# A change to a kernel

A Trainium2 kernel in raw Bass. Each change is traced through the code before it is run; then its result is given, and at the end why.

## The inputs

From the reference program:

~~~python
D_MODEL = 1024
BATCH = 1
SEQ = 512
DEPTH = 1
GRID_W = 64
CTX_LEN = 256
MLA_HEADS = 8
QK_NOPE = 64
QK_ROPE = 32
QK_DIM = QK_NOPE + QK_ROPE
V_DIM = 64
Q_LORA = 384
KV_LORA = 256
ROPE_THETA = 10000.0
Q_BLOCK = 128
F_GROUPS = 4
F_GROUP_DIM = 128
D_F = F_GROUPS * F_GROUP_DIM
OFF_Q = 0
OFF_KV = OFF_Q + Q_LORA
OFF_KPE = OFF_KV + KV_LORA
OFF_F = OFF_KPE + QK_ROPE
OFF_GA = OFF_F + D_F
OFF_GB = OFF_GA + D_MODEL
N_IN = OFF_GB + D_MODEL
N_EXPERTS = 16
D_EXPERT = 512
CAPACITY_FACTOR = 2
EPS = 1e-6
LRU_HEADS = 16
LRU_HEAD_DIM = 64
D_LRU = LRU_HEADS * LRU_HEAD_DIM
SC_GROUPS = 8
SC_GROUP_DIM = 64
D_SC = SC_GROUPS * SC_GROUP_DIM
D_MIX = D_LRU + D_SC
D_IN = 2 * D_LRU + 3 * D_SC
LRU_CONV_WIDTH = 4
SC_CONV_WIDTH = 3
RG_C = 8.0
D_FF = 3 * D_MODEL
FFN_CONV_WIDTH = 3
_drawn_inputs = setup_inputs
def setup_inputs(seed=0):
    out = dict(first_inputs(seed))
    for name, value in second_inputs(seed + 1).items():
        if name != "x":
            out[name + "_2"] = value
    return out
def setup_inputs(seed=0):
    import zlib
    import numpy as np
    out = dict(_drawn_inputs(seed))
    spreads = {}
    factors = {'ctx': 5.746,
     'c_ctx': 4.001,
     'b_mod': 3.425,
     'norm1_g': 8.0,
     'q_a_norm_g': 8.0,
     'kv_a_norm_g': 8.0,
     'w_q_up': 3.367,
     'q_norm_g': 8.0,
     'k_norm_g': 8.0,
     'norm2_g': 7.982,
     'norm1_g_2': 3.651,
     'lru_ba_2': 64.0,
     'lru_bx_2': 64.0,
     'norm2_g_2': 22.408,
     'final_g_2': 7.484,
     'lru_conv_b_2': 8.0}
    for name, (base, spread) in spreads.items():
        noise = np.random.default_rng([zlib.crc32(name.encode()), seed]).standard_normal(out[name].shape)
        drawn = base * np.exp(spread * noise) if base else spread * noise
        out[name] = __import__('jax').numpy.asarray(drawn.astype(out[name].dtype))
    for name, factor in factors.items():
        out[name] = (out[name] * factor).astype(out[name].dtype)
    return out
~~~

## The kernel

This version passes the check below. Parts that the changes do not touch are left out, as marked.

~~~python
import concourse.bass as bass
from concourse import mybir
from contextlib import ExitStack
F32 = mybir.dt.float32
F32R = mybir.dt.float32r
I32 = mybir.dt.int32
U32 = mybir.dt.uint32
ALU = mybir.AluOpType
ACT = mybir.ActivationFunctionType
AX = mybir.AxisListType
P = 128
T = 512
TC = 256
TK = T + TC
D = 1024
KD = D // P
EPS = 1e-6
# ... lines 18 to 25 left out
TT = T // P
# ... lines 27 to 30 left out
PAIRS = NE // 2
# ... lines 32 to 34 left out
FF = 3072 // P
QUARTERS = 4
FQ = FF // QUARTERS
# ... lines 38 to 44 left out
B = 128
# ... lines 46 to 48 left out
FH = T // 2
HH = H // 2
QW = HH * QK
# ... lines 52 to 71 left out
        self.at = {}
    def add(self, *name):
        assert name not in self.at, name
        self.at[name] = len(self.at)
# ... lines 76 to 82 left out
        self.bank, self.freed, self.prev = [], [], []
# ... lines 84 to 117 left out
def raw_chunks():
# ... lines 119 to 123 left out
    for name, k, split in SECTIONS:
        if name == "mod_b":
            continue
# ... lines 127 to 133 left out
RAW_OF_RAW = [n for n, (s, _) in enumerate(CHUNKS) if not s]
RAW_OF_SPLIT = [n for n, (s, _) in enumerate(CHUNKS) if s]
SPLIT0 = {s: section_start(s, True) for s, _, sp in SECTIONS if sp}
RAW_N = {s: sum(k for _, k, _ in SECTIONS[:i]) for i, (s, _, _) in enumerate(SECTIONS)}
# ... lines 138 to 148 left out
def split_steps():
# ... lines 150 to 187 left out
    for q in range(QUARTERS):
        for i in range(FQ):
# ... lines 190 to 192 left out
RES2 = 2 * KD + PAIRS * KD
PRE_Q = 2 * KD + QL + KL
PRE_SC = PRE_Q + KD
PRE_FF = PRE_SC + SC + LRU
GATES_AFTER = {3: (0,), 4: (1, 2), 5: (3,), 6: (4,), 7: (5,)}
GATES_LAST = (6, 7)
X_BANKS = (3, 4, 0, 1, 6, 0, 1, 6)
R_BANKS = (2, 2, 3, 2, 2, 2, 2, 3)
# ... lines 201 to 208 stand in the diff
    s1 = SPLIT0["s1"]
    p.add("ssqx_rows", by="act", bank=6)
    p.add("ssq_x", by=("rcol_done", 1), bank=5)
    for g in range(4):
        p.add("rows", g, by="act", bank=6)
# ... lines 214 to 217 left out
    p.add("ssq_cc", by=("rcol_done", 2), bank=7)
# ... lines 219 to 228 left out
    p.add("ssq_c", by=("rcol_done", 3))
# ... lines 230 to 245 left out
    for half in range(2):
# ... lines 247 to 257 left out
    def four_o(j, bank=None):
        p.add("four_o", j, by=("resid_done", j + 1), split=blocks(s1, S1_FO[j], NF), bank=bank)
# ... lines 260 to 304 left out
    for t, half in X_TOK[2:4]:
        p.add("x_tok", t, half, by="act")
    p.add("aff_t", bank=7)
    for t, half in X_TOK[4:]:
# ... lines 309 to 334 left out
        for half in range(2):
# ... lines 336 to 360 left out
    for j in range(KD):
        p.add("mix_o", j, by=("resid_done", RES2 + j + 1), split=blocks(SPLIT0["w_out_2"], j * 12 * B, 12),
# ... lines 363 to 365 left out
    for q in range(QUARTERS):
        for i in range(FQ):
            p.add("ff_g", q, i, by=("accg_done", q * FQ + i + 1), split=blocks(w, (q * 144 + i * 16) * B, 8))
            p.add("ff_u", q, i, by=("accu_done", q * FQ + i + 1), split=blocks(w, (q * 144 + i * 16 + 8) * B, 8))
        for j in range(KD):
            p.add("ff_o", q, j, by=("resid_done", RES2 + (1 + q) * KD + j + 1), split=blocks(w, (q * 144 + 96 + j * 6) * B, 6))
    return p
PLAN = make_plan()
TILE = PLAN.tiles
# ... lines 375 to 389 left out
FFN_TILES = 2 * FQ + KD
FFN_CHUNKS = 9
def build(nc, stream, cols_d, x_d, ctx_d, router_d, wab_d, rope_d, rope_t_d, rot_d, dftc_d, ident_d, iota_d, xt_d, out):
    with ExitStack() as ctx:
        base = 16512
        def at(name, kb, shape, dt=F32):
            return nc.alloc_sbuf_tensor_at(name, shape, dt, offset=base + int(kb * 1024))
        def sem(name):
            return ctx.enter_context(nc.semaphore(name))
# ... lines 399 to 402 left out
        R = 80
        x1 = at("x1", R + 96, [P, KD, T])
# ... lines 405 to 407 left out
        ident = at("ident", R + 125.25, [P, P])
# ... lines 409 to 412 left out
        def part(off, n):
            return small[:, off:off + n]
        a1, a1c, a2 = part(0, 8), part(8, 8), part(16, 8)
        eps, csil = part(24, 1), part(32, 16)
        nc8, c8 = part(64, 8), part(72, 8)
        sp_z, sp_s, sp_s2, sp_p = part(80, 8), part(88, 8), part(96, 8), part(104, 8)
# ... lines 419 to 424 stand in the diff
        hc_lo = at("hc_lo", R + 40, [P, KD, TC], F32R)
        x0 = at("x0", R + 48, [P, KD, T])
        c0 = at("c0", R + 64, [P, KD, TC])
        sq_x0 = at("sq_x0", R + 72, [P, KD, T])
        sq_c0 = at("sq_c0", R + 88, [P, KD, TC])
        pre = at("pre", R + 96, [P, 2, T])
        mod_in = [at(f"mod_in{i}", R + kb, [P, KD, 2 * P]) for i, kb in enumerate((0, 16, 8, 24, 32, 40, 72, 80))]
# ... lines 432 to 461 left out
        four_sin = at("four_sin", R + 76, [P, 2, FH])
# ... lines 463 to 468 left out
        k_tok = [at(f"k_tok{t}", R + kb, [P, H, QK]) for t, kb in enumerate((104, 107, 110, 28, 12, 15))]
# ... lines 470 to 477 left out
        probs = [at(f"probs{k}", R + kb, [P, T]) for k, kb in enumerate((92, 94, 96, 32, 42, 44))]
# ... lines 479 to 492 left out
        sq_acc3 = at("sq_acc3", R + 88, [P, T])
        router_g = at("router_g", R + 88, [P, KD, 32])
        lg_sb = at("lg_sb", R + 90, [P, T])
        xg = at("xg", R + 32, [P, 4, D])
        tokid = at("tokid", R + 126.5 + 184 / 256, [P, TT, 2], F32R)
        ids = at("ids", R + 126.5 + 192 / 256, [P, PAIRS], U32)
        h2t = at("h2t", R + 56, [P, TT, D])
# ... lines 500 to 502 left out
        ye_hi = at("ye_hi", R + 72, [P, 2, D], F32R)
        ye_lo = at("ye_lo", R + 80, [P, 2, D], F32R)
# ... lines 505 to 537 left out
        ylru_lo = at("ylru_lo", R + 64, [P, LRU, T], F32R)
        ff_hi = at("ff_hi", R + 48, [P, FQ, T], F32R)
        ff_lo = at("ff_lo", R + 60, [P, FQ, T], F32R)
        acc_g = at("acc_g", R + 0, [P, 2, T])
        acc_u = at("acc_u", R + 4, [P, 2, T])
        ff_gl = at("ff_gl", R + 8, [P, 2, T])
# ... lines 544 to 550 stand in the diff
        psum = nc.alloc_psum_tensor("psum", [P, 8, T], F32)
        first_pre = psum[:, PLAN.bank[TILE["rows", 0]], :]
        raw_full = [sem(f"raw_full{i}") for i in range(NRAW)]
        ex_full = [sem(f"ex_full{i}") for i in range(NEX)]
        ex_used = sem("ex_used")
# ... lines 556 to 562 left out
        tile_full = sem("tile_full")
# ... lines 564 to 580 left out
        sq_done = sem("sq_done")
        sq_added = sem("sq_added")
        group_summed = sem("group_summed")
        rows_copied = sem("rows_copied")
        cols_done = sem("cols_done")
        pre_done = sem("pre_done")
        act_seq = sem("act_seq")
        dve_seq = sem("dve_seq")
# ... lines 589 to 600 left out
        resid_done = sem("resid_done")
        router_g_done = sem("router_g_done")
        rcol_done = sem("rcol_done")
# ... lines 604 to 625 left out
        v_ready = sem("v_ready")
        mult_done = sem("mult_done")
        glu_done = sem("glu_done")
        acc_done = sem("acc_done")
        accg_done = sem("accg_done")
# ... lines 631 to 636 stand in the diff
        out_done = sem("out_done")
        z_done = sem("z_done")
        gl_in = sem("gl_in")
        lru_i_done = sem("lru_i_done")
        gl_done = sem("gl_done")
        ffz_done = sem("ffz_done")
        freeing = {"act": freed_act, "dve": freed_dve, "lo_done": lo_done, "resid_done": resid_done,
# ... lines 644 to 646 left out
                   "rcol_done": rcol_done, "lru_b_done": lru_b_done}
        block = ctx.enter_context(nc.Block())
        def col(name, j=0, n=1):
            return cols[:, COLS[name] + j:COLS[name] + j + n]
        def bank(*name):
            return psum[:, PLAN.bank[TILE[name]], :]
        def full(eng, *name):
            eng.wait_ge(tile_full, TILE[name] + 1)
        @block.sync
        def _(sp):
            sp.dma_start(cols[:], cols_d).then_inc(cols_in, 16)
            def load(n, slot):
                sp.dma_start(raw[:, slot, :], stream[n, :, :]).then_inc(raw_full[slot], 16)
            for i in range(4):
                sp.dma_start(x0[:, 2 * i:2 * i + 2, :], x_d[:, 2 * i:2 * i + 2, :]).then_inc(x_in[i], 16)
            sp.dma_start(ident[:], ident_d).then_inc(ident_in, 16)
            def load_mod(i):
                sp.dma_start(mod_in[i][:], stream[len(CHUNKS) + PAIRS * EX_CHUNKS + i, :, :]
# ... lines 665 to 672 left out
            sp.wait_ge(tile_full, TILE["ssqx_rows"] + 1)
            load_mod(6)
            load_mod(7)
            sp.dma_start(c0[:], ctx_d).then_inc(ctx_in, 16)
            load(3, 3)
            sp.dma_start(dftc[:], dftc_d).then_inc(consts_in, 16)
            sp.dma_start(iota[:], iota_d).then_inc(consts_in, 16)
            sp.dma_start(router[:], router_d).then_inc(consts_in, 16)
            sp.dma_start(rotm[:], rot_d).then_inc(consts_in, 16)
            sp.dma_start(rope_cs[NOPE:QK, :, :], rope_d).then_inc(consts_in, 16)
            sp.dma_start(rope_t[:], rope_t_d).then_inc(consts_in, 16)
            def refill(n):
                split, k = CHUNKS[n - NRAW]
                if split:
                    sp.wait_ge(w_lo_done, k + 1)
                else:
                    sp.wait_ge(macc_done, k + 1)
# ... lines 690 to 692 left out
            def load_ex(m):
                sp.dma_start(ex(m), stream[len(CHUNKS) + m, :, :]).then_inc(ex_full[m % NEX], 16)
            for i, m in enumerate(EX_FIRST[:-1]):
                if i < NRAW:
                    sp.wait_ge(w_lo_done, CHUNKS[RING_EX - NRAW + i][1] + 1)
                elif i < NRAW + 2 * NHL:
                    sp.wait_ge(tile_full, LAST["split", LAST_SPLIT - NHL + (i - NRAW) // 2] + 1)
                else:
                    sp.wait_ge(tile_full, TILE["merged", KD - 1] + 1)
                load_ex(m)
            for t, half in X_TOK:
                w = slice(half * T, half * T + T)
                sp.wait_ge(freed_act, PLAN.freed_count(TILE["x_tok", t, half]))
                sp.dma_start(xt_d[t * P:(t + 1) * P, w], h2t[:, t, w]).then_inc(xt_in, 16)
            sp.wait_ge(xt_in, 16 * len(X_TOK))
            sp.wait_ge(gathered[0], 16)
            load_ex(EX_FIRST[-1])
            def load_next(n):
                sp.wait_ge(ex_used, last_in(n % NRAW) + 1)
                load(n, n % NRAW)
            for m in range(NEX, PAIRS * EX_CHUNKS):
                if m == PAIRS * EX_CHUNKS - 2:
                    load_next(RING_EX)
                sp.wait_ge(ex_used, m - NEX + 1)
                load_ex(m)
            for n in range(RING_EX + 1, RING_EX + NRAW):
# ... lines 719 to 732 stand in the diff
            nc.gpsimd.memset(ones[:], 1.0).then_inc(ones_done, 1)
            for s in range(2):
                if s == 0:
                    pool.wait_ge(w_hi_first, 1)
                else:
                    pool.wait_ge(w_hi_done, 1)
                w = slice(s * CH // 2, (s + 1) * CH // 2)
                nc.gpsimd.tensor_tensor(w_lo[:, 0, w], raw[:, 0, w], w_hi[:, 0, w].bitcast(F32), ALU.subtract)\
                    .then_inc(w_lo_first if s == 0 else w_lo_done, 1)
            def lo(c, slot, raw_slot):
# ... lines 743 to 745 left out
                if c == LAST_SPLIT + 1:
                    pool.wait_ge(lo_done, SPLITS["g", KD - 1] + 1)
                    w = slice(0, CH // 2)
                    nc.gpsimd.tensor_tensor(w_lo[:, slot, w], raw[:, raw_slot, w], w_hi[:, slot, w].bitcast(F32),
                                            ALU.subtract).then_inc(w_lo_half, 1)
                    w = slice(CH // 2, CH)
# ... lines 752 to 756 left out
            def gather_tokens():
                pool.wait_ge(xt_in, 16 * len(X_TOK))
                for i in range(PAIRS):
                    pool.wait_ge(ids_done, i + 1)
                    if i >= 4:
                        pool.wait_ge(tile_full, TILE["xe", i - 4, 1] + 1)
# ... lines 763 to 765 left out
            def add_probs(h):
                if h >= 2:
                    pool.wait_ge(tile_full, TILE["sums", h // 2 - 1] + 1)
                acc = psums[h % 2]
                for k in range(1, KT if h < H - 1 else KT - 1):
# ... lines 771 to 773 left out
                    nc.gpsimd.tensor_tensor(acc[:], probs[0][:] if k == 1 else acc[:], probs[k][:], ALU.add)\
# ... lines 775 to 783 left out
        def _(pe):
            mm = nc.tensor.matmul
            seen = [0]
            def open_tile(*name):
                t = TILE[name]
                prev = PLAN.prev[t]
                if prev is not None:
                    pe.wait_ge(freeing[PLAN.freed[prev][0]], PLAN.freed_count(prev))
                return psum[:, PLAN.bank[t], :]
            def weights(base, off, width):
# ... lines 794 to 802 left out
                elif c + 1 > seen[0]:
# ... lines 804 to 806 left out
            def mm3(o, w, x, start, stop):
                mm(o, w[0], x[0], start=start, stop=False)
                mm(o, w[0], x[1], start=False, stop=False)
                return mm(o, w[1], x[0], start=False, stop=stop)
            def done(ins):
                ins.then_inc(tile_full, 1)
# ... lines 813 to 842 left out
            def columns(o, at, src, tiles, rows=P, start=True, stop=True):
                for t in range(tiles):
                    last = mm(o[:, at + t:at + t + 1], src[:, t * P:(t + 1) * P], one[0:rows, :],
                              start=start and t == 0, stop=stop, skip_group_check=True)
                return last
# ... lines 848 to 853 left out
            def wait_rcol():
                rcols[0] += 1
                pe.wait_ge(rcol_done, rcols[0])
# ... lines 857 to 866 left out
            for j in range(KD):
                pe.wait_ge(sq_done, j // 2 + 1)
# ... lines 869 to 898 left out
            for k in range(KD):
                for i in range(QL + KL):
# ... lines 901 to 907 left out
                    if k == 5 and i == 2:
                        o = open_tile("ssqc_rows")
                        pe.wait_ge(sq_done, 5)
# ... lines 911 to 954 left out
            for g in range(NF + 1):
                if g < NF:
                    pe.wait_ge(lo_done, SPLITS["f", g] + 1)
                    for half in range(2):
                        o = open_tile("f_ch", g, half)
                        for t in range(2):
                            tok = slice((2 * half + t) * P, (2 * half + t + 1) * P)
# ... lines 962 to 981 left out
            for half in range(2):
                for t in range(TT):
                    o = open_tile("uq", half, t)
                    tok = slice(t * P, t * P + P)
# ... lines 986 to 1008 left out
            def token_rows(o, t, off):
                tok = slice(t * P, t * P + P)
# ... lines 1011 to 1077 left out
            for h in range(H):
                b = h % 2
                for k in range(KT):
# ... lines 1081 to 1084 left out
                    tok = slice(k * P, k * P + P)
# ... lines 1086 to 1105 left out
            added = [0]
            def acc_columns(acc):
                added[0] += KD - 2
                pe.wait_ge(sq_added, added[0])
                columns(psum[:, 7, :], 0, acc[:], TT, stop=False)
            def last_columns(norm, buf, slots):
                pe.wait_ge(sq_done, SQ0 + (norm + 1) * KD)
                columns(psum[:, 7, :], 0, buf[:, (KD - 2) % slots, :], TT, start=False).then_inc(cols_done, 1)
            def group_squares(b):
                for i in range(4):
                    pe.wait_ge(sq_done, SQ0 + KD + 4 * b + i + 1)
                    last = mm(psum[32 * i:32 * i + 32, 6, :], ones[:, 0:32], sq_8[:, 4 * b + i, :], start=b == 0, stop=b == 1)
                last.then_inc(group_summed, 1)
            def group_columns():
# ... lines 1120 to 1122 left out
                last.then_inc(cols_done, 1)
            def rstd_rows():
                wait_rcol()
                broadcast(psum[:, 6, :], 0, TT).then_inc(bc_full, 1)
# ... lines 1127 to 1131 left out
            def logit_rows(b):
                pe.wait_ge(resid_done, KD + 4 * b + 4)
# ... lines 1134 to 1234 left out
            for i in range(PAIRS):
# ... lines 1236 to 1263 left out
                for k in range(FE):
                    last = nc.tensor.transpose(o[:, k * P:(k + 1) * P], act_r[:, k * P:(k + 1) * P], ident[:])
# ... lines 1266 to 1280 left out
            def gates(j):
                o_r, o_i = open_tile("lru_r", j), open_tile("lru_i", j)
                pe.wait_ge(conv_done, j + 1)
                for s in range(2):
                    a, b = slice(s * HD, s * HD + HD), slice((1 - s) * HD, (1 - s) * HD + HD)
                    last_r = mm(o_r[a, :], wab[a, 0, j, :], conv_u[a, j % 3, :], start=True, stop=True)
                    if s == 1:
                        done(last_r)
                    last_i = mm(o_i[b, :], wab[a, 1, j, :], conv_u[a, j % 3, :], start=True, stop=True)
# ... lines 1290 to 1301 left out
            project_two((open_tile("lru_x", 0), open_tile("lru_x", 1)),
                        lambda i, k: weights(w2, (i * KD + k) * B, B), bx, SPLITS["g", 0], behind=sums_behind)
# ... lines 1304 to 1306 left out
            project_two((open_tile("lru_x", 2),), lambda i, k: weights(w2, (2 * KD + k) * B, B), bx, SPLITS["g", 0],
                        behind=rows_behind)
# ... lines 1309 to 1316 left out
            for j in range(SC):
                for i, name in enumerate(("sc_c", "sc_x", "sc_b")):
# ... lines 1319 to 1332 left out
            def bank_free(q, t):
                t -= 5
                if t < 0 and isinstance(q, int) and q == 0:
                    prev = PLAN.prev[FFN0 + t + 5]
                    pe.wait_ge(freeing[PLAN.freed[prev][0]], PLAN.freed_count(prev))
                elif t < 0:
                    pe.wait_ge(resid_done, q * KD + RES2 + t + KD + 1)
                elif t < 2 * FQ:
# ... lines 1341 to 1347 stand in the diff
                    if c + 1 > got[0]:
                        pe.wait_ge(w_lo_done, q * FFN_CHUNKS + ffc + c + 1)
                        got[0] = c + 1
                    return w_hi[:, (ffc + c) % NHL, o:o + B], w_lo[:, (ffc + c) % NHL, o:o + B]
                bank_free(q, 0)
                bank_free(q, 1)
                project_two((psum[:, 0, :], psum[:, 1, :]), lambda i, k: ww((i * KD + k) * B), bx, SPLITS["g2", 0])
                behind(1)
                for t in range(2, FFN_TILES):
                    if t == 2 * FQ:
                        bank_free(q, t)
                        bank_free(q, t + 1)
                        for k in range(FQ):
                            pe.wait_ge(lo_done, q * FQ + SPLITS["ff", 0, k] + 1)
                            for i in range(2):
                                last = mm3(psum[:, (t + i) % 5, :], ww((2 * FQ * KD + i * FQ + k) * B),
                                           (ff_hi[:, k, :], ff_lo[:, k, :]), k == 0, k == FQ - 1)
                                if k == FQ - 1:
                                    done(last)
# ... lines 1367 to 1372 stand in the diff
                        for k in range(KD):
                            last = mm3(o, ww((t * KD + k) * B), bx(k), k == 0, k == KD - 1)
                    else:
                        j = t - 2 * FQ
                        for k in range(FQ):
                            last = mm3(o, ww((2 * FQ * KD + j * FQ + k) * B), (ff_hi[:, k, :], ff_lo[:, k, :]),
                                       k == 0, k == FQ - 1)
                    done(last)
                    behind(t)
            def norm_behind(t):
                if t == 1:
                    acc_columns(sq_acc2)
                    last_columns(2, sq_2, 4)
                if t == 2:
                    rstd_rows()
# ... lines 1388 to 1415 stand in the diff
            A = nc.scalar.activation
            nsplit = [0]
            def split_weights(t):
                while 0 < nsplit[0] < NSPLIT and SPLIT_DUE[nsplit[0]] <= t:
                    c = nsplit[0]
                    n = RAW_OF_SPLIT[c]
                    if SPLIT_DUE[c]:
                        act.wait_ge(tile_full, SPLIT_DUE[c])
# ... lines 1424 to 1426 left out
                    A(w_hi[:, c % NHL, :], raw[:, n % NRAW, :], ACT.Copy).then_inc(w_hi_done, 1)
# ... lines 1428 to 1432 left out
            def hi(dst, src, **kw):
                A(dst, src, ACT.Identity if "bias" in kw else ACT.Copy, **kw).then_inc(hi_done, 1)
            pres = [0]
            def hi_of_pre(dst, src, **kw):
                pres[0] += 1
                act.wait_ge(pre_done, pres[0])
                hi(dst, src, **kw)
            act.wait_ge(cols_in, 16)
            A(csil, col("cond", 0, 16), ACT.Silu)
            act.wait_ge(cpad_zero, 1)
            A(cpad[:, :, 0:2], col("cond", 0, 16).rearrange("p (k c) -> p k c", c=2), ACT.Silu).then_inc(silu_done, 1)
            for i in range(4):
                act.wait_ge(x_in[i], 16)
                A(sq_x0[:, 2 * i:2 * i + 2, :], x0[:, 2 * i:2 * i + 2, :], ACT.Square).then_inc(sq_done, 1)
            def rows_copy(g):
# ... lines 1448 to 1450 left out
                A(mod_rows[:, g % 2, :], o, ACT.Copy).then_inc(freed_act, 1)
            def h_hi_part(j):
                hi_of_pre(h_hi[:, j, :], first_pre if j == 0 else pre[:, j % 2, :], bias=mod[:, j, 0:1])
            A(sum_x[:], take("ssqx_rows"), ACT.Copy).then_inc(freed_act, 1)
            for g in range(4):
                if g == 3:
                    act.wait_ge(ctx_in, 16)
                    A(sq_c0[:], c0[:], ACT.Square).then_inc(sq_done, 1)
                rows_copy(g)
                if g == 0:
                    act.wait_ge(raw_full[0], 16)
                    A(w_hi[:, 0, 0:CH // 2], raw[:, 0, 0:CH // 2], ACT.Copy).then_inc(w_hi_first, 1)
                for j in range(2 * g, 2 * g + 2):
                    h_hi_part(j)
                    if j == 0:
                        A(w_hi[:, 0, CH // 2:CH], raw[:, 0, CH // 2:CH], ACT.Copy).then_inc(w_hi_done, 1)
                        nsplit[0] += 1
            A(sum_c[:], take("ssqc_rows")[:, 0:TC], ACT.Copy).then_inc(freed_act, 1)
            for j in range(KD):
                hi_of_pre(hc_hi[:, j, :], pre[:, j % 2, 0:TC], bias=mod[:, j, 1:2])
            act.wait_ge(consts_in, 16 * 6)
            A(dftc_hi[:], dftc[:], ACT.Copy).then_inc(act_seq, 1)
            def square(dst, src):
                A(dst, src, ACT.Square).then_inc(sq_done, 1)
# ... lines 1475 to 1479 left out
            for s in range(2):
                w = slice(T, TK) if s else slice(0, T)
                A(sqk[NOPE:QK, w], take("kpe", s)[0:ROPE, 0:w.stop - w.start], ACT.Square).then_inc(act_seq, 1)
# ... lines 1483 to 1490 left out
            for g in range(NF + 1):
# ... lines 1492 to 1499 left out
                if g >= 1:
                    A(four_sin[:, g % 2, :], take("four_s", g - 1)[:, 0:FH], ACT.Copy).then_inc(freed_act, 1)
# ... lines 1502 to 1504 left out
            for half in range(2):
                for t in range(TT):
# ... lines 1507 to 1510 left out
                    A(sqs_q[:, n % 2, :], o[:, 0:QW], ACT.Square).then_inc(qsq_done, 1)
# ... lines 1512 to 1518 left out
            for t in range(KT):
# ... lines 1520 to 1522 left out
                A(sqs_k[:, t % 2, :], o, ACT.Square).then_inc(ksq_done, 1)
            for t in range(KT):
                A(v[:, t, :], take("v", t), ACT.Copy).then_inc(freed_act, 1)
# ... lines 1526 to 1534 left out
            def max_row(h):
                A(q_hi[h % 2][QK:QK + 1, :], take("mx_row", h)[0:1, :], ACT.Copy, scale=-1.0).then_inc(freed_act, 1)
            def output(h):
                act.wait_ge(o_full, h + 1)
                r0 = (h % 2) * VD
                A(att[r0:r0 + VD, h // 2, :], psum[VD - r0:2 * VD - r0, 6 + h % 2, :], ACT.Copy).then_inc(o_raw, 1)
            def output_sums(j):
# ... lines 1542 to 1544 left out
                A(rs[:], o, ACT.Copy).then_inc(freed_act, 1)
# ... lines 1546 to 1549 left out
            for h in range(H):
# ... lines 1551 to 1555 left out
                for k in range(KT):
# ... lines 1557 to 1559 left out
                    A(probs[k][:], o, ACT.Exp, scale=QK ** -0.5).then_inc(freed_act, 1)
# ... lines 1561 to 1574 left out
            act.dma_start(x1[:], x_d).then_inc(x_again, 16)
# ... lines 1576 to 1581 left out
            added = [0]
            def residual_squares(names, buf, base, slots=2, part=None, acc=None):
                for j in range(KD):
                    if names is not None:
                        split_weights(TILE[names + (j,)])
                    act.wait_ge(resid_done, base + j + 1)
                    if part is not None:
                        hi(b_hi[:, j, :], x1[:, j, :], scale=col(part, j))
                    if acc is None:
                        dst = buf[:, j, :]
                    elif j == 0:
                        dst = acc[:]
                    else:
                        if j > slots:
                            act.wait_ge(sq_added, added[0] + j - slots)
                        dst = buf[:, (j - 1) % slots, :]
                    A(dst, x1[:, j, :], ACT.Square).then_inc(sq_done, 1)
                if acc is not None:
                    added[0] += KD - 2
                if names is not None:
                    split_weights(TILE[names + (KD - 1,)] + 1)
            residual_squares(("merged",), sq, KD, acc=sq_acc)
            A(lg_sb[:], take("lg_rows"), ACT.Copy).then_inc(rows_copied, 1)
# ... lines 1605 to 1607 left out
            A(sp_z, sp_z, ACT.Exp, scale=-1.0).then_inc(act_seq, 1)
            for t, half in X_TOK:
                o = take("x_tok", t, half)
                w = slice(half * T, half * T + T)
                A(h2t[:, t, w], o, ACT.Copy, scale=rcol[:, t:t + 1]).then_inc(freed_act, 1)
            def dispatched(i, u):
                o = take("xe", i, u)
                for j in range(4):
                    k = 4 * u + j
                    ins = A(xe[:, i % 2, k, :], o[:, j * P:(j + 1) * P], ACT.Identity, bias=mod[:, 3 * KD + k, 0:1],
                            scale=a2[:, k:k + 1])
# ... lines 1619 to 1638 left out
            def next_part(j):
                act.wait_ge(resid_done, RES2 - KD + j + 1)
                hi(b_hi[:, j, :], x1[:, j, :], scale=col("norm1_g_2", j))
            def next_square(j):
                A(sq_8[:, j, :], x1[:, j, :], ACT.Square).then_inc(sq_done, 1)
# ... lines 1644 to 1654 left out
            A(sum_rows[:], psum[:, 6, :], ACT.Copy).then_inc(rows_copied, 1)
            def lru_gates(j):
                A(lru_a[:, j, :], take("lru_r", j), ACT.Sigmoid, bias=col("lru_ba_2", j)).then_inc(freed_act, 1)
                o = take("lru_i", j)
                for s in range(2):
                    a, b = slice(s * HD, s * HD + HD), slice((1 - s) * HD, (1 - s) * HD + HD)
                    ins = A(lru_b[a, j, :], o[b, :], ACT.Sigmoid, bias=cols[a, COLS["lru_bx_2"] + j:COLS["lru_bx_2"] + j + 1])
                ins.then_inc(lru_i_done, 1)
                act.wait_ge(freed_act, PLAN.freed_count(TILE["lru_r", j]))
                A(lru_v[:, j, :], lru_a[:, j, :], ACT.Tanh, scale=c8[:, j:j + 1]).then_inc(av_done, 1)
            def lru_decay():
                for j in range(LRU):
                    A(lru_a[:, j, :], lru_a[:, j, :], ACT.Exp, scale=nc8[:, j:j + 1]).then_inc(act_seq, 1)
# ... lines 1668 to 1670 left out
                    A(a_sq[j % 2][:], lru_a[:, j, :], ACT.Square).then_inc(a_sq_done, 1)
                act.wait_ge(v_ready, LRU)
                for j in range(LRU):
                    A(lru_v[:, j, :], lru_v[:, j, :], ACT.Sqrt).then_inc(mult_done, 1)
# ... lines 1675 to 1700 left out
            residual_squares(("mix_o",), sq_2, RES2, 4, "norm2_g_2", sq_acc2)
            nc.scalar.preload_act_table(ACT.Gelu_apprx_tanh)
# ... lines 1703 to 1705 left out
            for q in range(QUARTERS):
                for i in range(FQ):
                    g = q * FQ + i
                    for half, name, acc in ((0, "ff_g", acc_g), (1, "ff_u", acc_u)):
# ... lines 1710 to 1715 left out
                        A(acc[:, g % 2, :], o, ACT.Copy, scale=wcol).then_inc(acc_done, 1)
                    act.wait_ge(accg_done, g + 1)
                    A(ff_gl[:, g % 2, :], acc_g[:, g % 2, :], ACT.Gelu_apprx_tanh).then_inc(glu_done, 1)
                    act.wait_ge(pre_done, pf + g + 1)
                    if i == 0 and q >= 1:
                        full(act, "ff_o", q - 1, KD - 1)
# ... lines 1722 to 1734 stand in the diff
            n = [0]
            def link(ins):
                n[0] += 1
                ins.then_inc(dve_seq, 1)
                dve.wait_ge(dve_seq, n[0])
            def pre_(ins):
                ins.then_inc(pre_done, 1)
            def lo(dst, src, hi_part, *name):
                dve.wait_ge(hi_done, SPLITS[name] + 1)
                return V.tensor_tensor(dst, src, hi_part.bitcast(F32), ALU.subtract)
# ... lines 1745 to 1749 left out
            V.memset(eps, EPS).then_inc(z_done, 1)
            def mod_evac(g):
                view = lambda t: t.rearrange("p (s m c) -> p s m c", s=2, c=2)
                b = col("b_mod", 0, 2 * KD).rearrange("p (s m) -> p s m", s=2)[:, :, 2 * g:2 * g + 2].unsqueeze(3)\
# ... lines 1754 to 1757 left out
            def mod_b_evac(k):
                m = 16 + 2 * k
                V.tensor_tensor(mod[:, m:m + 2, 0], take("mod_b", k)[:, 0:2], col("b_mod", m, 2), ALU.add)\
                    .then_inc(modb_done, 1)
            def modulation_b(c):
# ... lines 1763 to 1769 left out
                acc = psum[:, 7, c % 2 * 2 * B:(c % 2 + 1) * 2 * B].rearrange("p (m c) -> p m c", m=2)
                link(V.tensor_scalar(acc, w[:, :, 0, :], csil[:, 0:1], None, ALU.mult))
                for k in range(1, KD):
                    ins = V.scalar_tensor_tensor(out=acc if k < KD - 1 else macc[:, c % 4, :, :], in0=w[:, :, k, :],
                                                 scalar=csil[:, 2 * k:2 * k + 1], in1=acc, op0=ALU.mult, op1=ALU.add)
# ... lines 1775 to 1777 left out
            def inverse_norms(src, n, groups):
                v_, t, y = src[:, 32:32 + n], src[:, 48:48 + n], ny[:, 0:n]
                for a, m, scale in groups:
                    link(V.tensor_scalar(v_[:, a:a + m], src[:, a:a + m], scale, EPS, ALU.mult, ALU.add))
                newton(v_, t, y, rcol[:, 0:n]).then_inc(rcol_done, 1)
            def newton(v_, t, y, r):
                link(V.tensor_scalar(t.bitcast(I32), v_.bitcast(I32), 1, None, ALU.logical_shift_right))
                link(V.tensor_scalar(y.bitcast(I32), t.bitcast(I32), -1.0, float(0x5F3759DF), ALU.mult, ALU.add))
                for i in range(3):
                    link(V.scalar_tensor_tensor(out=t, in0=v_, scalar=-0.5, in1=y, op0=ALU.mult, op1=ALU.mult))
# ... lines 1788 to 1797 left out
            def mk0(src, a, r, w):
                def f(j):
                    if j >= 2:
                        dve.wait_ge(lo_done, SPLITS[w, j - 2] + 1)
                    elif w == "hc":
                        dve.wait_ge(lo_done, SPLITS["h", KD - 2 + j] + 1)
                    dst = first_pre if w == "h" and j == 0 else pre[:, j % 2, 0:src.shape[2]]
                    return V.scalar_tensor_tensor(out=dst, in0=src[:, j, :], scalar=a[:, j:j + 1],
                                                  in1=r, op0=ALU.mult, op1=ALU.mult)
                return f
            def lo0(dst, hi_t, i, w, width):
                def f(j):
                    dve.wait_ge(hi_done, SPLITS[w, j] + 1)
                    src = first_pre if w == "h" and j == 0 else pre[:, j % 2, 0:width]
# ... lines 1812 to 1829 left out
            for j in range(QL):
                o = take("cq", j)
                nsq += 1
                dve.wait_ge(sq_done, nsq)
                free(V.tensor_scalar(cqg[:, j, :], o, col("q_a_norm_g", j), None, ALU.mult))
            sums = [0]
            def latent_sum(dst, src):
                V.tensor_tensor(dst, dst, src, ALU.add).then_inc(latent_sums, 1)
# ... lines 1838 to 1841 left out
            for j in range(KL):
                o = take("ckv", j)
                nsq += 1
                dve.wait_ge(sq_done, nsq)
# ... lines 1846 to 1848 left out
            dve.wait_ge(sq_done, nsq + 1)
# ... lines 1850 to 1881 left out
            for g in range(NF + 1):
# ... lines 1883 to 1888 left out
                if g >= 1:
# ... lines 1890 to 1893 left out
                    V.tensor_tensor(y[:, T - 1:FH:-1], o[:, 1:FH], s[:, 1:FH], ALU.subtract).then_inc(four_done, 1)
# ... lines 1895 to 1900 left out
            def q_sums(half):
                v_ = bank("uq", half, 0)[:, QW:QW + TT * HH]
# ... lines 1903 to 1946 left out
            def four_gate(j):
                o = take("four_o", j)
                dve.wait_ge(freed_act, PLAN.freed_count(TILE["gb", j]))
                V.tensor_tensor(gbf[:, j, :], o, gbf[:, j, :], ALU.mult).then_inc(resid_done, 1)
# ... lines 1951 to 2039 left out
            def residual(j, name, base, scale=None):
# ... lines 2041 to 2046 left out
                ins.then_inc(resid_done, 1)
            nrms, added = [0], [0]
            def add_square(norm, j, acc, buf, slots):
                if not 1 <= j < KD - 1:
                    return
                dve.wait_ge(sq_done, SQ0 + norm * KD + j + 1)
                V.tensor_tensor(acc[:], acc[:], buf[:, (j - 1) % slots, :], ALU.add).then_inc(sq_added, 1)
                added[0] += 1
                dve.wait_ge(sq_added, added[0])
            def inverse():
                nrms[0] += 1
                dve.wait_ge(cols_done, nrms[0])
                inverse_norms(psum[:, 7, :], TT, [(0, TT, 1.0 / D)])
            def rstd_rows():
                dve.wait_ge(bc_full, nrms[0] - 1)
# ... lines 2062 to 2065 left out
            def low_part(part, k, gain):
                dve.wait_ge(hi_done, SPLITS[part, k] + 1)
# ... lines 2068 to 2087 left out
            V.tensor_copy(tokid[:].rearrange("p t c -> p (t c)"), col("tok", 0, 2 * TT))
            V.tensor_tensor_scan(tri[:], ones[:], ident[:], 0.0, ALU.mult, ALU.add).then_inc(tri_done, 1)
# ... lines 2090 to 2093 left out
            dve.wait_ge(rcol_done, 4)
# ... lines 2095 to 2104 left out
            for r in range(CAP // 8):
                src = o if r == 0 else work[:]
# ... lines 2107 to 2144 left out
            def pair_rows(i):
                V.tensor_copy(pair_r[:, i % 2, :].rearrange("p (e c) -> p e c", e=2),
                              ident[0:NE, 2 * i:2 * i + 2].unsqueeze(2).to_broadcast([NE, 2, CAP])).then_inc(pair_done, 1)
# ... lines 2148 to 2235 left out
            for j in range(SC):
# ... lines 2237 to 2246 left out
                tap = lambda k: col("sc_conv_w_2", k * SC + j)
# ... lines 2248 to 2275 left out
            residual_parts(("mix_o",), RES2, "norm2_g_2", "g2", lambda j: None,
                           lambda k: add_square(2, k, sq_acc2, sq_2, 4))
            inverse()
            rstd = rstd_kept()
            cw = COLS["ffn_conv_w_2"]
            for q in range(QUARTERS):
                for i in range(FQ + 1):
                    if i < FQ:
                        g = q * FQ + i
                        for half, name, acc in ((0, "ff_g", acc_g), (1, "ff_u", acc_u)):
# ... lines 2286 to 2289 left out
                            a = acc[:, g % 2, :]
# ... lines 2291 to 2297 left out
                        if g >= 2:
                            p = SPLITS["ff", (g - 2) // FQ, (g - 2) % FQ]
                            dve.wait_ge(lo_done, p + 1)
                        pre_(V.tensor_tensor(ff_pre[:, g % 2, :], acc_u[:, g % 2, :], ff_gl[:, g % 2, :], ALU.mult))
                    if i >= 1:
# ... lines 2303 to 2321 stand in the diff
    from concourse.bass_utils import run_bass_kernel_spmd as run
    a = {k: np.ascontiguousarray(v) for k, v in inputs.items()}
    f = np.float32
    def tiles(w, m=B):
        k, n = w.shape
        return w.reshape(k // P, P, n // m, m).transpose(1, 2, 0, 3).reshape(P, -1)
# ... lines 2328 to 2337 left out
    dft = rows(np.concatenate([np.cos(ang[:, :FH + 1]), -np.sin(ang[:, 1:FH])], axis=1).astype(f))
# ... lines 2339 to 2344 left out
    for axis, pos in enumerate((tt // 64, tt % 64)):
# ... lines 2346 to 2363 left out
    mod_a = [w_mod[k * P:(k + 1) * P, base + q * 2 * P:base + (q + 1) * 2 * P]
             for q in range(4) for base in (0, D) for k in range(KD)]
# ... lines 2366 to 2380 left out
    for half in range(2):
# ... lines 2382 to 2385 left out
    def paired(ws, i, n, col):
        return [ws[2 * i + s][k * P:(k + 1) * P, col:col + T] for k in range(n) for s in range(2)]
# ... lines 2388 to 2449 left out
~~~

## The check

Each version is built for the chip and then run in the instruction-level simulator with its race detector on. The run must end, and the outputs must be finite and agree with the reference within bounds. A version can fail by a data race, a semaphore race, a deadlock, NaN or inf, wrong values, a read of memory that it has not written, or a refusal by the build. The simulator fills memory that was never written with NaN and refuses most reads of bytes that still belong to an earlier tile.

## Change 1, to the kernel above

~~~diff
--- before.py
+++ after.py
@@ -201,8 +201,10 @@
 I_BANKS = (5, 7, 4, 3, 5, 7, 0, 1)
 SQ0 = 5 + QL + KL + 1
 X_TOK = [(t, half) for t in range(TT) for half in range(2)]
-Y_TILES = [(half, t) for half in range(2) for t in range(TT)]
-Y_BANKS = (5, 6, 0, 1, 2, 3, 4, 5)
+Y_TILES = [(t, half) for t in range(TT) for half in range(2)]
+Y_BANKS = (0, 2, 1, 3, 4, 0, 5, 1)
+LAST_BANKS = (4, 5)
+SUM_BANKS = (7, 6)
 BEHIND_YE, BEHIND_GATE, BEHIND_UP, BEHIND_ACT = (0, 1, 2), (3, 4), (5, 6), (7,)
 def make_plan():
     p = Plan()
@@ -419,6 +421,7 @@
         mx2, mxq, gcol = part(112, 8), part(120, 4), part(128, 8)
         ny, rcol, kpe_s = part(136, 10), part(146, 10), part(156, KT)
         shift_r = part(168, NE)
+        root = part(208, TT)
         h_hi = at("h_hi", R + 0, [P, KD, T], F32R)
         h_lo = at("h_lo", R + 16, [P, KD, T], F32R)
         hc_hi = at("hc_hi", R + 32, [P, KD, TC], F32R)
@@ -544,7 +547,8 @@
         ff_pre = at("ff_pre", R + 12, [P, 2, T])
         sq_last = at("sq_last", R + 80, [P, 4, T])
         y_out = at("y_out", R + 16, [P, TT, D])
-        diag_g = at("diag_g", R + 112, [P, KD, P])
+        diag_g = at("diag_g", R + 112, [P, P])
+        x_gain = at("x_gain", R + 32, [P, KD - 1, T])
         def ex(m):
             s = EX_SLOT[m % NEX]
             return ex_ring[:, s, :] if s < NEX - 1 else ex_last[:]
@@ -631,6 +635,8 @@
         accu_done = sem("accu_done")
         sp_done = sem("sp_done")
         diag_done = sem("diag_done")
+        x_gain_done = sem("x_gain_done")
+        root_done = sem("root_done")
         y_full = sem("y_full")
         y_act = sem("y_act")
         y_dve = sem("y_dve")
@@ -719,14 +725,11 @@
                 load_next(n)
             for n in range(RING_EX + NRAW, len(CHUNKS)):
                 refill(n)
-            for n, (half, t) in enumerate(Y_TILES):
-                if n % 2 == 0:
-                    sp.wait_ge(y_act, n // 2 + 1)
-                else:
-                    sp.wait_ge(y_dve, n // 2 + 1)
-                w = slice(half * T, half * T + T)
-                sp.dma_start(out[:, t, w], y_out[:, t, w]).then_inc(out_done, 16)
-            sp.wait_ge(out_done, 16 * len(Y_TILES))
+            for t in range(TT):
+                sp.wait_ge(y_act, t + 1)
+                sp.wait_ge(y_dve, t + 1)
+                sp.dma_start(out[:, t, :], y_out[:, t, :]).then_inc(out_done, 16)
+            sp.wait_ge(out_done, 16 * TT)
         @block.gpsimd
         def _(pool):
             nc.gpsimd.memset(cpad[:], 0.0).then_inc(cpad_zero, 1)
@@ -1341,7 +1344,7 @@
                     pe.wait_ge((accg_done, accu_done)[t % 2], q * FQ + t // 2 + 1)
                 else:
                     pe.wait_ge(resid_done, q * KD + RES2 + KD + t - 2 * FQ + 1)
-            def quarter(q, behind=lambda t: None):
+            def quarter(q, behind=lambda t: None, last_half=None):
                 got = [0]
                 def ww(off):
                     c, o = off // CH, off % CH
@@ -1367,6 +1370,18 @@
                         continue
                     if t == 2 * FQ + 1:
                         continue
+                    if t == FFN_TILES - 1 and last_half is not None:
+                        for s in range(2):
+                            if s == 0:
+                                bank_free(q, t)
+                            for k in range(FQ):
+                                tok = slice(s * FH, s * FH + FH)
+                                last = mm3(psum[:, LAST_BANKS[s], 0:FH], ww((2 * FQ * KD + (KD - 1) * FQ + k) * B),
+                                           (ff_hi[:, k, tok], ff_lo[:, k, tok]), k == 0, k == FQ - 1)
+                                if k == FQ - 1:
+                                    done(last)
+                                last_half(s, k)
+                        continue
                     bank_free(q, t)
                     o = psum[:, t % 5, :]
                     if t < 2 * FQ:
@@ -1388,28 +1403,45 @@
             quarter(0, norm_behind)
             with pe.Fori(1, QUARTERS - 1) as q:
                 quarter(q)
-            quarter(QUARTERS - 1)
-            acc_columns(sq_acc3)
             def token_tile(n):
-                half, t = Y_TILES[n]
+                t, half = Y_TILES[n]
                 o = psum[:, Y_BANKS[n], :]
+                pe.wait_ge(x_gain_done, KD - 1 if half else 4)
+                if half:
+                    pe.wait_ge(resid_done, RES2 + 5 * KD + t // 2)
                 if n == 2:
-                    pe.wait_ge(resid_done, RES2 + 4 * KD + 4)
-                elif n == 3:
                     pe.wait_ge(resid_done, RES2 + 4 * KD + 5)
-                elif n == 4:
-                    pe.wait_ge(resid_done, RES2 + 5 * KD)
-                elif n == 7:
-                    pe.wait_ge(y_act, 1)
+                if n >= 6 or n == 4:
+                    pe.wait_ge(resid_done, RES2 + 5 * KD + (n >= 6))
+                if n in (5, 7):
+                    pe.wait_ge(y_act, (n - 3) // 2)
                 for k in range(4):
-                    last = mm(o[:, k * P:(k + 1) * P], x1[:, half * 4 + k, t * P:(t + 1) * P], diag_g[:, half * 4 + k, :],
-                              start=True, stop=True)
+                    w, tok, j = slice(k * P, (k + 1) * P), slice(t * P, (t + 1) * P), half * 4 + k
+                    if j < KD - 1:
+                        last = nc.tensor.transpose(o[:, w], x_gain[:, j, tok], ident[:])
+                    else:
+                        last = mm(o[:, w], x1[:, j, tok], diag_g[:], start=True, stop=True)
                 last.then_inc(y_full, 1)
-            pe.wait_ge(diag_done, KD)
-            pe.wait_ge(resid_done, RES2 + 4 * KD + 4)
-            token_tile(0)
-            last_columns(3, sq_last, 4)
-            for n in range(1, len(Y_TILES)):
+            def half_columns(s):
+                tok = slice(s * FH, s * FH + FH)
+                o = psum[:, SUM_BANKS[s], :]
+                columns(o, 0, sq_acc3[:, tok], 2, stop=False)
+                pe.wait_ge(sq_done, SQ0 + 4 * KD + s)
+                columns(o, 0, sq_last[:, (KD - 2) % 4, tok], 2, start=False).then_inc(cols_done, 1)
+            def last_half(s, k):
+                if s == 0 and k == FQ - 1:
+                    pe.wait_ge(diag_done, 1)
+                    for n in (0, 2):
+                        token_tile(n)
+                if s == 1 and k == 3:
+                    added[0] += KD - 2
+                    pe.wait_ge(sq_added, added[0])
+                    half_columns(0)
+            quarter(QUARTERS - 1, last_half=last_half)
+            for n in (1, 3, 4):
+                token_tile(n)
+            half_columns(1)
+            for n in (6, 5, 7):
                 token_tile(n)
         @block.scalar
         def _(act):
@@ -1722,13 +1754,35 @@
                     hi(ff_hi[:, i, :], ff_pre[:, g % 2, :])
                 for j in range(KD):
                     split_weights(TILE["ff_o", q, j])
-            residual_squares(None, sq_last, RES2 + 4 * KD, 4, acc=sq_acc3)
-            act.wait_ge(rcol_done, 7)
-            for n in range(0, len(Y_TILES), 2):
-                half, t = Y_TILES[n]
-                act.wait_ge(y_full, n + 1)
-                A(y_out[:, t, half * T:half * T + T], psum[:, Y_BANKS[n], :], ACT.Copy, scale=rcol[:, t:t + 1])\
-                    .then_inc(y_act, 1)
+            nc.scalar.preload_act_table(ACT.Sqrt)
+            for j in range(KD - 1):
+                act.wait_ge(resid_done, RES2 + 4 * KD + j + 1)
+                if j > 4:
+                    act.wait_ge(sq_added, added[0] + j - 4)
+                A(sq_acc3[:] if j == 0 else sq_last[:, (j - 1) % 4, :], x1[:, j, :], ACT.Square).then_inc(sq_done, 1)
+                A(x_gain[:, j, :], x1[:, j, :], ACT.Copy, scale=col("final_g_2", j)).then_inc(x_gain_done, 1)
+            def last_square(s):
+                tok = slice(s * FH, s * FH + FH)
+                act.wait_ge(resid_done, RES2 + 5 * KD + s)
+                if s == 0:
+                    act.wait_ge(sq_added, added[0] + KD - 1 - 4)
+                A(sq_last[:, (KD - 2) % 4, tok], x1[:, KD - 1, tok], ACT.Square).then_inc(sq_done, 1)
+            def square_root(s):
+                act.wait_ge(cols_done, 4 + s)
+                A(root[:, 2 * s:2 * s + 2], psum[:, SUM_BANKS[s], 0:2], ACT.Sqrt, scale=1.0 / D, bias=eps)\
+                    .then_inc(root_done, 1)
+            def first_half(t):
+                act.wait_ge(rcol_done, 7 + t // 2)
+                act.wait_ge(y_full, (1, 2, 5, 6)[t])
+                A(y_out[:, t, 0:T], psum[:, Y_BANKS[2 * t], :], ACT.Copy, scale=rcol[:, t:t + 1]).then_inc(y_act, 1)
+            last_square(0)
+            square_root(0)
+            first_half(0)
+            last_square(1)
+            first_half(1)
+            square_root(1)
+            first_half(2)
+            first_half(3)
         @block.vector
         def _(dve):
             V = nc.vector
@@ -2303,19 +2357,41 @@
                         g = q * FQ + i - 1
                         lo(ff_lo[:, i - 1, :], ff_pre[:, g % 2, :], ff_hi[:, i - 1, :], "ff", q, i - 1).then_inc(lo_done, 1)
                 if q == 0:
-                    for j in range(KD):
-                        V.tensor_scalar(diag_g[:, j, :], ident[:], col("final_g_2", j), None, ALU.mult).then_inc(diag_done, 1)
-                for j in range(KD):
+                    V.tensor_scalar(diag_g[:], ident[:], col("final_g_2", KD - 1), None, ALU.mult).then_inc(diag_done, 1)
+                for j in range(KD if q < QUARTERS - 1 else KD - 1):
                     residual(j, ("ff_o", q, j), RES2 + (1 + q) * KD)
                     if q == QUARTERS - 1:
                         add_square(3, j, sq_acc3, sq_last, 4)
-            inverse()
-            dve.wait_ge(rcol_done, 7)
-            for n in range(1, len(Y_TILES), 2):
-                half, t = Y_TILES[n]
-                dve.wait_ge(y_full, n + 1)
-                V.tensor_scalar(y_out[:, t, half * T:half * T + T], psum[:, Y_BANKS[n], :], rcol[:, t:t + 1], None, ALU.mult)\
+            def half_residual(s):
+                dve.wait_ge(tile_full, TILE["ff_o", QUARTERS - 1, KD - 1] + 1 + s)
+                tok = slice(s * FH, s * FH + FH)
+                V.tensor_tensor(x1[:, KD - 1, tok], psum[:, LAST_BANKS[s], 0:FH], x1[:, KD - 1, tok], ALU.add)\
+                    .then_inc(resid_done, 1)
+            def half_inverse(s):
+                nrms[0] += 1
+                dve.wait_ge(cols_done, nrms[0])
+                src = psum[:, SUM_BANKS[s], :]
+                v_, t_, y = src[:, 32:34], src[:, 48:50], ny[:, 2 * s:2 * s + 2]
+                link(V.tensor_scalar(v_, src[:, 0:2], 1.0 / D, EPS, ALU.mult, ALU.add))
+                dve.wait_ge(root_done, s + 1)
+                link(V.reciprocal(y, root[:, 2 * s:2 * s + 2]))
+                link(V.scalar_tensor_tensor(out=t_, in0=v_, scalar=-0.5, in1=y, op0=ALU.mult, op1=ALU.mult))
+                link(V.tensor_tensor(t_, t_, y, ALU.mult))
+                V.scalar_tensor_tensor(out=rcol[:, 2 * s:2 * s + 2], in0=t_, scalar=1.5, in1=y, op0=ALU.add, op1=ALU.mult)\
+                    .then_inc(rcol_done, 1)
+            def second_half(t):
+                dve.wait_ge(rcol_done, 7 + t // 2)
+                dve.wait_ge(y_full, (3, 4, 7, 8)[t])
+                V.tensor_scalar(y_out[:, t, T:D], psum[:, Y_BANKS[2 * t + 1], :], rcol[:, t:t + 1], None, ALU.mult)\
                     .then_inc(y_dve, 1)
+            half_residual(0)
+            half_inverse(0)
+            half_residual(1)
+            second_half(0)
+            second_half(1)
+            half_inverse(1)
+            second_half(2)
+            second_half(3)
 def kernel(**inputs):
     import numpy as np
     import concourse.bacc as bacc
~~~

### Trace

1. The hunks, in order.
 - Y_TILES becomes token-major, Y_BANKS = (0,2,1,3,4,0,5,1), and LAST_BANKS (4,5) and SUM_BANKS (7,6) are new.
 - `root = part(208, TT)` is new in `small`.
 - diag_g shrinks to [P,P] at R+112; x_gain [P,7,T] is new at R+32 (14 KiB, to R+46).
 - Semaphores x_gain_done and root_done are new.
 - sync: four output DMAs, one per t, each after y_act and y_dve reach t+1.
 - PE: `quarter` gets last_half; the last ff_o tile is split by token halves into banks 4 and 5; token_tile, half_columns and the final order are rewritten.
 - ScalarE: per-j squares and x_gain copies, half squares, Sqrt, output halves.
 - VectorE: one diag, seven residuals, then half residuals, half inverses and output halves.

2. Tile numbering. FFN_TILES = 2*6+8 = 20. bank_free(q,t) uses t-5, with bank t % 5. In quarter 3, t=19 takes bank 4 in the normal scheme, and ff_o j has t = 12+j: j=0→2, 1→3, 2→4, 3→0, 4→1, 5→2, 6→3, 7→4. LAST_BANKS[0]=4 agrees. bank_free(3,19): t-5=14, j=2, wait resid_done ≥ 3*8+RES2+8+2+1 = RES2+35, the third residual of quarter 3 (base RES2+32). Bank 4 is then free.

3. Does anything still use bank 5 for s=1? Earlier users are the pre-FFN plan tiles, and the FFN uses banks 0-4. The norm uses 7 and 6. Bank 5's last plan tile is left out, but resid_done at RES2+35 follows three quarters of VectorE work; PLAN tiles in bank 5 were consumed by ScalarE or VectorE long before. ACT's program order puts any such read before the FFN copies whose acc_done feeds those residuals. That closes.

4. tile_full counts. half 0 gives TILE["ff_o",3,7]+1 and half 1 gives +2. ff_o 3,7 is the last plan tile, so the extra count has no other waiter. `take` of an earlier tile is unaffected. ACT's split_weights(TILE["ff_o",q,j]) is no later count. half_residual(0) waits +1, half_residual(1) waits +2. Consistent.

5. resid_done counts. Seven residuals give RES2+39; half_residual(0) gives RES2+40 and half_residual(1) RES2+41. `RES2 + 4*KD` = RES2+32; `RES2+5*KD` = RES2+40. ACT last_square(0) waits +40, last_square(1) waits +41. Correct.

6. token_tile traced. n=0: (0,0), bank 0; waits x_gain_done ≥ 4. Bank 0 was last ff_o j=3; x_gain_done 4 means ACT passed resid_done RES2+36, so residual 3 read bank 0. n=2: (1,0), bank 1: j=4 residual is RES2+37, waited explicitly. n=1: (0,1), bank 2: last ff_o j=5; x_gain_done 7 implies RES2+39, plus wait RES2+40+0. x1[:,7,0:256] written by half 0: covered. n=3: (1,1), bank 3, ff_o j=6, covered by RES2+39. n=4: (2,0), bank 4, half 0 data read by half_residual(0); wait RES2+40. n=6: (3,0), bank 5, wait RES2+41. n=5: (2,1), bank 0: waits y_act 1, first_half(0), which read bank 0. resid +1 for t=2: RES2+41. n=7: bank 1, waits y_act 2, first_half(1), which read bank 1. Good.

7. y_full order. Issue order is 0,2,1,3,4,6,5,7. Counts: n=0→1, 2→2, 1→3, 3→4, 4→5, 6→6, 5→7, 7→8. first_half(t) reads n=2t: 1,2,5,6. second_half reads n=2t+1: 3,4,7,8. Both match.

8. Bank conflicts. n=0 and n=2 are issued after the s=0 group in bank 4, on banks 0 and 1. half_columns(0) writes bank 7 while s=1 accumulates in bank 5. Bank 7 was last used by the norm-2 inverse, finished before the FFN. `rstd` rows were in bank 6, and rstd_kept is left out; is `rstd` still bank 6 during the FFN? "rstd_kept" names a kept copy, and residual_parts' printed neighbours do not show it. half_columns(1) on bank 6 comes after the wait for sq_done SQ0+4*KD+1, hence after resid RES2+41; VectorE has by then finished every FFN read of rstd whichever place it lives in. Bank 6 is free of ACT as well, since its FFN copies precede last_square(1). In bank 7, ACT's square_root(0) and VectorE's half_inverse(0) may both touch it: ACT reads `psum[:, 7, 0:2]` after cols_done 4, while VectorE's tensor_scalar reads 0:2 and writes 32:34 of bank 7 after cols_done 4. Nothing orders these two before `dve.wait_ge(root_done, s + 1)`, which comes after the first link.

9. Is step 8 closed anywhere? ScalarE: `act.wait_ge(cols_done, 4 + s)` then `A(root..., psum[:, SUM_BANKS[s], 0:2], ACT.Sqrt...)`. VectorE: nrms[0] is 3 after three inverse() calls (norm 2 is the third, as last_columns(2,...) and rcol_done 7 suggest), so it waits cols_done ≥ 4 and then issues `link(V.tensor_scalar(v_, src[:, 0:2], ...))`. Both wait on the same PE increment and start together on bank 7, all four quadrants. The Trainium skill's PSUM page states that two engines on one bank and quadrant at once raise PSUM_COLLISION, reads against reads included, with nothing in hardware arbitrating. The order depends on preceding work: ACT has last_square(0) before, VectorE half_residual(0) before; both finish before cols_done 4, as last_columns needs the square. So both engines are idle at the wait and both instructions start on the same event. The same happens for s=1 unless one engine is late: ACT is after first_half(1), VectorE after second_half(1).

10. Does the bytes test matter? ACT reads columns 0:2; VectorE reads 0:2 and writes 32:34; the byte ranges of the write are disjoint from the read. A detector by bytes alone would see no conflict; the check's description of a data race counts a PSUM bank conflict among them.

11. Other places. sq_last slots: j=7 uses slot (6)%4=2; previous user j=3, added by add_square j=3; last_square(0) waits added+3. Slots j=5 waits added+1, right. add_square j in 1..6 waits SQ0+3*8+j+1; ACT increments per j; last squares at SQ0+32 and +33, matching half_columns' SQ0+4*KD+s. sq_added at s==1: added += 6; PE's total is three such norms, so all six adds. x_gain R+32..46: hc_hi/hc_lo/xg are older; ff_hi begins R+48, ff_gl R+8, y_out R+16..32. bx for FFN in hidden lines; b_hi/b_lo placement is left out, so overlap of R+32 is not settled. ACT writes x_gain[0] after resid RES2+33, which needs ff_o, issued after every bx read in quarter 3. That closes bx. root at 208..212: `tokid` at 184/256 KiB = float 184, ids at 192 ... 200; 208 is past both. rcol 0:2 and 2:4 waits 7, 8; rcol_done previously 6. PE transpose: fp32 into fp32, legal.

12. y_out R+16..32 written by ACT first_half(0) after rcol 7: sq users elsewhere. The bias eps is [P,1], written at the start.

13. Weighing: the counts, slots and banks of tiles close. What stays open is the unordered ScalarE read and VectorE read/write on SUM_BANKS[s], released by the same cols_done increment. It is present on every schedule for s=0. The forecast is a PSUM bank conflict, with a pass possible if only bytes are compared.

Verdict before the run: it fails with a data race (chance of passing: 42 in 100).

### Result

The version failed with a data race.

~~~text
PsumBankConflict: PSUM bank conflict (core 0): Activation READ(psum) and the earlier DVE WRITE(psum) both use PSUM bank 7, partitions 0-31, and nothing orders them: the earlier instruction is DVE instruction #1231 and engine Activation is only synchronized with DVE instructions through #1230.
Prior Instruction I-11341 : DVE TensorScalarPtr wait:S[cols_done]>=4 out=[dt.float32@psum_set+3616:[[4096, 128], [1, 2]]] in=[dt.float32@psum_set+3584:[[4096, 128], [1, 2]], 0.0009765625, 0.000001] op0=AluOpType.mult reverse0=False op1=AluOpType.add reverse1=False apply_transpose=False is_tensor_scalar_addr=False is_scalar_tensor_tensor=False is_tensor_tensor_scan=False negate_second_output=False  update:S[dve_seq]++1
Current Instruction I-8790 : ACT Activation wait:S[cols_done]>=4 out=[dt.float32@small_60_set+208:[[256, 128], [1, 2]]] in=[dt.float32@psum_set+3584:[[4096, 128], [1, 2]], dt.float32@small_60_set+24:[[256, 128], [1, 1]], 0.0009765625, 0] func=ActivationFunctionType.Sqrt  update:S[root_done]++1
~~~

## Trying a fix

Step 9 found it. DVE #1231, the `tensor_scalar` writing columns 32:34 of bank 7, and the Sqrt ACTIVATE reading 0:2 share `cols_done` ≥ 4. `root_done` is awaited one instruction late; raising that wait orders them, for bank 6 too, and keeps the Sqrt seed.

~~~diff
--- before.py
+++ after.py
@@ -2373,6 +2373,6 @@
                 src = psum[:, SUM_BANKS[s], :]
                 v_, t_, y = src[:, 32:34], src[:, 48:50], ny[:, 2 * s:2 * s + 2]
+                dve.wait_ge(root_done, s + 1)
                 link(V.tensor_scalar(v_, src[:, 0:2], 1.0 / D, EPS, ALU.mult, ALU.add))
-                dve.wait_ge(root_done, s + 1)
                 link(V.reciprocal(y, root[:, 2 * s:2 * s + 2]))
                 link(V.scalar_tensor_tensor(out=t_, in0=v_, scalar=-0.5, in1=y, op0=ALU.mult, op1=ALU.mult))
~~~

Every VectorE access of `SUM_BANKS[s]` in `half_inverse` now follows ScalarE's only read there, for both halves. No cycle arises: `square_root(0)` needs only `last_square(0)` and `cols_done` 4, and `square_root(1)` sits behind `first_half(1)`, whose `rcol_done` 7 and `y_full` 2 come earlier. No count or space changes. The remaining risk is a fault the first hid, such as the overlay of `x_gain` or of `root` on left-out tensors, or the last use of bank 5; the printed order makes those unlikely. Chance of passing: 87 in 100.

The patched version passed the check.

The run confirms that one wait, moved up by one instruction, removes the conflict for both halves; the patched version was not run on a chip. The patch cures the fault. It gives up only the overlap of the `tensor_scalar` with the Sqrt, which the bank rule forbids in any case, and the whole change stays. The forecast rightly left open what rested on left-out lines, the overlays and bank 5's last use, and the passing run bears it out.

## Why change 1 failed

The deciding rule is the Trainium skill's PSUM page: two engines in one bank and quadrant at once raise `PSUM_COLLISION`, even at disjoint columns and for reads against reads. Colliding reads mostly return wrong data, so a chip's output could be wrong when the two overlap (not run).

Before the change `inverse()` alone read bank 7 after `cols_done`, and ScalarE had no read of it there.

The trace in hindsight. The forecast was right. Step 8 decided it, naming the instruction pair and the late `root_done` wait; step 9 tied both to one `cols_done` increment. Step 13's doubt, "a pass possible if only bytes are compared", is settled by the message, which reports the bank.

False: step 8, "half_columns(1) on bank 6 comes after the wait for sq_done SQ0+4*KD+1"; the first `columns(o, 0, sq_acc3[:, tok], 2, stop=False)` writes the bank before that wait. What stands before it is the wait for `resid_done` RES2+40 in `token_tile(1)`, which also follows the FFN's reads, so the conclusion stands. False: step 10, "the check's description of a data race counts a PSUM bank conflict among them"; the check as printed does not mention PSUM banks, and only the message shows that it does. False as well: step 8, "finished before the FFN" of the norm-2 inverse; `norm_behind(1)` has PE write bank 7 only after the first two tiles of quarter 0, so that inverse ends inside the quarter. VectorE runs it before its own FFN loop, hence before every `resid_done` count that quarter 3 waits for, and bank 7 is still free. In step 9, the call that needs the square is now `half_columns(0)`, not `last_columns`. Steps 3 and 8 rest on left-out lines for banks 5 and 6; the patched version's pass reports no conflict there.

To carry over. When a change gives a second engine its own read or write of a PSUM bank, check that waits order it against every access of the other engine to that bank in the same 32-partition quadrants, disjoint columns and reads included, not just against the value it hands over.
